# A change to a kernel

A Trainium2 kernel in raw Bass. Each change is traced through the code before it is run; then its result is given, and at the end why.

## The inputs

From the reference program:

~~~python
D_MODEL = 1024
BATCH = 1
SEQ = 1024
DEPTH = 2
DEC_BATCH = 1
DEC_SEQ = 32
PAST_LEN = 512
CHUNK = 64
N_MIXERS = 2
N_ATT = (DEPTH + N_MIXERS - 1) // N_MIXERS
N_REC = DEPTH // N_MIXERS
EPS = 1e-6
N_HEADS = 8
ATT_WIDTH = D_MODEL
HEAD_DIM = ATT_WIDTH // N_HEADS
N_KV_HEADS = 2
GROUP = N_HEADS // N_KV_HEADS
KV_WIDTH = N_KV_HEADS * HEAD_DIM
IDX_HEADS = 8
IDX_DIM = 128
MAX_SELECT = 256
QBLK = 128
ROPE_THETA = 10000.0
ATT_SCALE = HEAD_DIM ** -0.5
IDX_SCALE = (IDX_HEADS * IDX_DIM) ** -0.5
ATT_IN = 2 * ATT_WIDTH + 2 * KV_WIDTH + IDX_HEADS * IDX_DIM + IDX_DIM + IDX_HEADS
REC_HEADS = 8
REC_DK = 128
REC_DV = D_MODEL // REC_HEADS
REC_KW = REC_HEADS * REC_DK
REC_WIDTH = REC_HEADS * REC_DV
REC_IN = 2 * REC_KW + 2 * REC_WIDTH
kernel_name = 'dsa_hgrn2_streaming_step'
_drawn_inputs = setup_inputs
def setup_inputs(seed: int = 0) -> dict:
    key = jax.random.key(seed)
    ks = jax.random.split(key, 14)
    nrm = lambda kk, shape, scale: jax.random.normal(kk, shape, jnp.float32) * scale
    return {
        'x_prompt': nrm(ks[0], (BATCH, SEQ, D_MODEL), 1.0),
        'x_sample': nrm(ks[1], (DEC_BATCH, DEC_SEQ, D_MODEL), 1.0),
        'cache_k': nrm(ks[2], (N_ATT, DEC_BATCH, PAST_LEN, N_KV_HEADS, HEAD_DIM), 1.0),
        'cache_v': nrm(ks[3], (N_ATT, DEC_BATCH, PAST_LEN, N_KV_HEADS, HEAD_DIM), 1.0),
        'cache_kidx': nrm(ks[4], (N_ATT, DEC_BATCH, PAST_LEN, IDX_DIM), 1.0),
        'state_rec': nrm(ks[5], (N_REC, DEC_BATCH, REC_HEADS, REC_DK, REC_DV), 0.3),
        'norm_w': 1.0 + nrm(ks[6], (DEPTH, D_MODEL), 0.02),
        'final_norm_w': 1.0 + nrm(ks[7], (D_MODEL,), 0.02),
        'att_w_in': nrm(ks[8], (N_ATT, D_MODEL, ATT_IN), D_MODEL ** -0.5),
        'att_w_out': nrm(ks[9], (N_ATT, ATT_WIDTH, D_MODEL), ATT_WIDTH ** -0.5),
        'rec_w_in': nrm(ks[10], (N_REC, D_MODEL, REC_IN), D_MODEL ** -0.5),
        'rec_w_out': nrm(ks[11], (N_REC, REC_WIDTH, D_MODEL), REC_WIDTH ** -0.5),
        'rec_gnorm_w': 1.0 + nrm(ks[12], (N_REC, REC_HEADS, REC_DV), 0.02),
        'rec_lb_logits': nrm(ks[13], (N_REC, REC_KW), 0.5),
    }
def setup_inputs(seed=0):
    import zlib
    import numpy as np
    out = dict(_drawn_inputs(seed))
    spreads = {}
    factors = {'state_rec': 7.621, 'final_norm_w': 2.863, 'rec_gnorm_w': 5.538}
    for name, (base, spread) in spreads.items():
        noise = np.random.default_rng([zlib.crc32(name.encode()), seed]).standard_normal(out[name].shape)
        drawn = base * np.exp(spread * noise) if base else spread * noise
        out[name] = __import__('jax').numpy.asarray(drawn.astype(out[name].dtype))
    for name, factor in factors.items():
        out[name] = (out[name] * factor).astype(out[name].dtype)
    return out
~~~

## The kernel

This version passes the check below. Parts that the changes do not touch are left out, as marked.

~~~python
from contextlib import ExitStack
import numpy as np
import concourse.bass as bass
from concourse import mybir
ALU = mybir.AluOpType
ACT = mybir.ActivationFunctionType
AX = mybir.AxisListType
F32 = mybir.dt.float32
F32R = mybir.dt.float32r
BF16 = mybir.dt.bfloat16
U32 = mybir.dt.uint32
U8 = mybir.dt.uint8
P = 128
D = 1024
KT = D // P
SEQ, DEC, PAST = 1024, 32, 512
T = SEQ + DEC
NT = (T + P - 1) // P
SAMPLE = NT - 1
CW = T // 3
EPS = 1e-6
# ... lines 22 to 38 left out
REC_TILES = [(_part, _head) for _head in range(RH) for _part in (REC_F, REC_Q, REC_V, REC_Z)]
# ... lines 40 to 42 left out
def rows(t):
    return DEC if t == SAMPLE else P
def span(t):
    return slice(t * P, t * P + rows(t))
# ... lines 47 to 57 left out
def build(nc, io):
    with ExitStack() as ctx:
        def sem(name):
            return ctx.enter_context(nc.semaphore(name))
        ps = [ctx.enter_context(nc.psum_tensor(f"bank{i}", [P, 512], F32)) for i in range(4)]
        wide = ctx.enter_context(nc.psum_tensor("wide", [P, 4, 512], F32))
# ... lines 64 to 66 left out
        half = space("minus_half", [P, 1])
        stats = space("stats", [P, 3, NT])
        hi_at, lo_at, third_at = (space.at + i * BIG for i in range(3))
        rest_at = space.at + 3 * BIG
        S = dict(io=io, sem=sem, ps=ps, wide=wide, ident=ident, columns=columns, half=half, stats=stats,
# ... lines 72 to 84 left out
        S["q_dram"] = nc.dram_tensor("q_rotated", (HEADS, HD, T), F32, kind="Internal").ap()
        S["h_dram"] = nc.dram_tensor("residual", (T, D), F32, kind="Internal").ap()
        S["g_dram"] = nc.dram_tensor("gated", (RH, DV, T), F32, kind="Internal").ap()
# ... lines 88 to 125 left out
def split_normed(dve, S, layer, bank, g, t, tr_ready, count, hi_done, lo_done, act_hi_done=None):
    r = rows(t)
    dve.wait_ge(tr_ready, count)
    x = bank.rearrange("p (k q) -> p k q", k=4)[:, :, 0:r]
    w = S["columns"][:, layer, 4 * g:4 * g + 4]
    hi = S["hn_hi"][:, 4 * g:4 * g + 4, span(t)]
    if act_hi_done:
        dve.wait_ge(act_hi_done, t + 1)
    else:
        own = count if layer else t + 1
        dve.tensor_tensor(hi, x, w.unsqueeze(2).to_broadcast([P, 4, r]), ALU.mult).then_inc(hi_done, 1)
        dve.wait_ge(hi_done, own)
    for k in range(4):
        last = dve.scalar_tensor_tensor(S["hn_lo"][:, 4 * g + k, span(t)], x[:, k], w[:, k:k + 1],
                                        hi[:, k].bitcast(F32), ALU.mult, ALU.subtract)
    last.then_inc(lo_done, 1)
# ... lines 142 to 145 left out
        last = pe.matmul(out, l, r, start=n == 0, stop=n == len(passes) - 1)
    return last
def out_weights_hi(act, S, c):
    (ks, cols), n = weight_pieces()[c], c // 2
    act.copy(S["wo_hi"][n][:, ks, :], S["wo_raw"][:, ks, cols]).then_inc(S["wo_hi_done"], 1)
# ... lines 151 to 155 left out
def split_weights_hi(act, S, c):
    slot = c % W_SLOTS
    act.wait_ge(S["raw_in"][slot], 16 * (c // W_SLOTS + 1))
    act.copy(S["w_hi"][:, slot], S["w_raw"][:, slot]).then_inc(S["w_hi_done"], 1)
def split_weights_lo(pool, S, c):
    slot = c % W_SLOTS
# ... lines 162 to 173 stand in the diff
                             start=k == 0 and (x, y) == kinds[0], stop=k == KT - 1 and (x, y) == kinds[-1])
    return last
def out_bank(S, t, n):
    return S["wide"][:, 2 + t, :] if t < 2 and n == 0 else S["ps"][(2 * t + n) % 4][:]
def norm_stats_pool(pool, stats, half, t, squares_ready, count, pool_order, rstd_ready):
    r = rows(t)
    pool.wait_ge(squares_ready, count)
    pool.tensor_scalar(stats[0:r, 1, t:t + 1], stats[0:r, 0, t:t + 1], 1.0 / D, EPS, ALU.mult,
                       ALU.add).then_inc(pool_order, 1)
    pool.wait_ge(pool_order, t + 1)
    pool.tensor_tensor(stats[0:r, 2, t:t + 1], stats[0:r, 1, t:t + 1], half[0:r, :],
                       ALU.pow).then_inc(rstd_ready, 1)
def token_rows(io, t):
    if t == SAMPLE:
        return io["x_sample"][0]
    return io["x_prompt"][0, span(t), :]
def cached_keys(score):
    return score[:, 0:PAST // P * 384].rearrange("p (b c) -> p b c", b=PAST // P)
def layers(nc, S, space):
    swapped = space("swapped", [P, 3, CW])
# ... lines 194 to 196 left out
    S["signs"] = space("signs", [P, D], BF16)
# ... lines 198 to 221 left out
def input_norm(nc, S):
    io, sem, ps, wide = S["io"], S["sem"], S["ps"], S["wide"]
    stats, half, ident, columns = S["stats"], S["half"], S["ident"], S["columns"]
    ident_in, rows_in, norm_in = sem("ident_in"), sem("rows_in"), sem("norm_in")
    x_in, wv_in = [sem(f"x_in{i}") for i in range(3)], [sem(f"wv_in{i}") for i in range(2)]
    half_ready, squares_ready, mean_ready, rstd_ready = sem("half_ready"), sem("sq0"), sem("mean0"), sem("rstd0")
    columns_ready, columns_out = sem("columns_ready"), sem("columns_out")
    xn_ready, tr_ready, hi_done, lo_done = sem("xn_ready"), sem("tr_ready"), sem("hn_hi0"), sem("hn_lo0")
# ... lines 230 to 235 left out
    xin = space("xin", [P, 3, D])
    xn = space("xn", [P, 2, D])
    wv_raw, wv_lo, wv_hi = S["wv_raw"], S["wv_lo"], space("wv_hi", [P, KT, VW], F32R)
    junk = S["relu"][:].rearrange("p s c -> p (s c)")
    norm_w = S["swapped"][:].rearrange("p s c -> p (s c)")[:, 0:D]
    KV = KVH * HD
    def sync(sp):
        for t in range(NT):
            if t >= 3:
                sp.wait_ge(xn_ready, t - 2)
                sp.wait_ge(squares_ready, t - 2)
            sp.dma_start(xin[0:rows(t), t % 3, :], token_rows(io, t)).then_inc(x_in[t % 3], 16)
# ... lines 248 to 269 left out
    def scalar(act):
        def upper(t):
            for g in range(2):
                act.wait_ge(tr_ready, 2 * t + g + 1)
                act.copy(S["hn_hi"][:, 4 * g:4 * g + 4, span(t)], transposed(t, g)).then_inc(hi_done, 1)
        def value_weights(g):
            ks = slice(4 * g, 4 * g + 4)
            act.wait_ge(wv_in[g], 32)
            act.copy(wv_hi[:, ks, :], wv_raw[:, ks, :]).then_inc(wv_hi_done, 1)
        def read_v(t):
            act.wait_ge(v_ready, t + 1)
            src = wide[token_block(t)[1], 2 + t % 2, :]
            act.copy(S["v"][0:rows(t), t, :], src[:, 0:KV])
            act.mul(S["wi"][0:rows(t), t, :], src[:, KV:VW], IDX_SCALE).then_inc(v_read, 1)
        for t in range(NT):
            r = rows(t)
            act.wait_ge(x_in[t % 3], 16 * (t // 3 + 1))
            if t:
                act.wait_ge(squares_ready, t)
            act.activation(junk[0:r], xin[0:r, t % 3, :], ACT.Square,
                           accum_out=stats[0:r, 0, t:t + 1]).then_inc(squares_ready, 1)
# ... lines 291 to 299 left out
                split_weights_hi(act, S, t - FIRST_WEIGHT - 2)
        upper(NT - 1)
        for t in range(NT - 3, NT):
            read_v(t)
    def gpsimd(pool):
        pool.memset(half[:], -0.5).then_inc(half_ready, 1)
        pool.wait_ge(half_ready, 1)
        for t in range(NT):
            norm_stats_pool(pool, stats, half, t, squares_ready, t + 1, mean_ready, rstd_ready)
            if 0 <= t - FIRST_WEIGHT - 2 < W_SLOTS:
                split_weights_lo(pool, S, t - FIRST_WEIGHT - 2)
    def vector(dve):
        def scale(t):
            r = rows(t)
            dve.wait_ge(rstd_ready, t + 1)
            if t >= 2:
                dve.wait_ge(tr_ready, 2 * (t - 1))
            dve.scalar_tensor_tensor(xn[0:r, t % 2, :], xin[0:r, t % 3, :], stats[0:r, 2, t:t + 1],
                                     norm_w[0:r], ALU.mult, ALU.mult).then_inc(xn_ready, 1)
        def lower(t):
            for g in range(2):
                dve.wait_ge(hi_done, 2 * t + g + 1)
                at = slice(4 * g, 4 * g + 4)
                dve.tensor_tensor(S["hn_lo"][:, at, span(t)], transposed(t, g),
                                  S["hn_hi"][:, at, span(t)].bitcast(F32), ALU.subtract).then_inc(lo_done, 1)
        def value_weights(g):
            ks = slice(4 * g, 4 * g + 4)
# ... lines 327 to 335 left out
        for t in range(1, NT):
# ... lines 337 to 339 left out
            if t == 4:
                dve.wait_ge(columns_ready, 1)
                dve.tensor_copy(columns[:].rearrange("p l k -> p (l k)"), wide[:, 0, 0:4 * KT]).then_inc(columns_out, 1)
    def tensor(pe):
        def values(t, g):
            pe.wait_ge(lo_done, 2 * t + g + 1)
            pe.wait_ge(wv_lo_done, g + 1)
            for k in range(4 * g, 4 * g + 4):
                for x, w in ((S["hn_hi"], wv_hi), (S["hn_hi"], wv_lo), (S["hn_lo"], wv_hi)):
                    last = pe.matmul(wide[:, 2 + t % 2, 0:VW], x[:, k, token_block(t)[0]], w[:, k, :],
# ... lines 350 to 353 left out
        for t in range(NT + 1):
            if t < NT:
                r = rows(t)
                pe.wait_ge(xn_ready, t + 1)
                for g in range(2):
                    if t >= 2:
                        pe.wait_ge(lo_done, 2 * (t - 2) + g + 1)
# ... lines 361 to 364 left out
                    last.then_inc(tr_ready, 1)
            if t == 4:
                pe.wait_ge(rows_in, 48)
                pe.transpose(wide[:, 0, 0:4 * KT], by_row[:], ident[0:4 * KT, 0:4 * KT]).then_inc(columns_ready, 1)
# ... lines 369 to 378 left out
def attention_project(nc, S):
    io, sem, ps, wide, hn = S["io"], S["sem"], S["ps"], S["wide"], (S["hn_hi"], S["hn_lo"])
# ... lines 381 to 403 left out
    N = len(units)
# ... lines 405 to 412 left out
    after = {}
# ... lines 414 to 424 left out
    def rotated(i):
        kind, c, part, target = units[i]
# ... lines 427 to 429 left out
    lo_done, v_read = S["w_lo_done"], S["v_read"]
# ... lines 431 to 436 left out
    k_tr, k_out, stored, open_done = sem("k_tr"), sem("k_out"), [sem("stored0"), sem("stored1")], sem("open_done")
# ... lines 438 to 448 left out
    if True:
        def sync(sp):
# ... lines 451 to 454 left out
            def store_q(c, parts):
                for i, (kind, tile, part, head) in enumerate(units):
                    if kind == "q" and tile == c and part in parts:
                        sp.wait_ge(rope_done, n_rope[i + 1])
                        sp.dma_start(q_dram[head, :, part * CW:(part + 1) * CW],
                                     relu[:, n_q[i] % 2, 0:CW]).then_inc(q_stored[n_q[i] % 2], 16)
            def store_rows(t):
# ... lines 462 to 467 left out
                sp.dma_start(k_dst.rearrange("t h d -> t (h d)"), src[:, 0:256]).then_inc(stored[t % 2], 16)
                sp.dma_start(ki_dst, src[:, 256:384]).then_inc(stored[t % 2], 16)
# ... lines 470 to 537 left out
        def scalar(act):
# ... lines 539 to 548 left out
            def count_signs(step):
                act.wait_ge(proposed, step + 1)
                for i in SIGNED:
                    t = itiles[i]
                    act.activation(signs[0:rows(t), 0:keys(t)], score[0:rows(t), at[t]:at[t] + keys(t)], ACT.Sign,
                                   bias=bits[0:rows(t), (step + 1) % 2, i:i + 1].bitcast(F32), scale=-1.0,
                                   accum_out=counts[0:rows(t), i:i + 1]).then_inc(act_counted, 1)
# ... lines 556 to 631 left out
        def vector(dve):
# ... lines 633 to 658 left out
            def turn():
                link(dve.tensor_tensor(flat(0), counts[:, NI:2 * NI], limits[:, 0, :], ALU.is_ge))
                step(dve.tensor_scalar(flat(1), flat(0), 2.0, -1.0, ALU.mult, ALU.add))
                link(dve.tensor_tensor(flat(2), flat(0), limits[:, 2, :], ALU.mult))
                link(dve.tensor_tensor(flat(2), flat(2), limits[:, 1, :], ALU.add))
                for i, t in enumerate(itiles):
                    step(dve.tensor_scalar(sel[:, 3, i:i + 1], flat(2)[:, i:i + 1], -2.0 if i in SIGNED else -1.0,
                                           keys(t) + 1.0, ALU.mult, ALU.add))
                for i, t in enumerate(itiles):
                    r = rows(t)
                    step(dve.tensor_scalar(tile(i, t), tile(i, t), sel[0:r, 1, i:i + 1], None, ALU.mult))
                dve.wait_ge(order, n_order)
                for t in itiles:
                    close(t)
                dve.wait_ge(order, n_order)
            def count(i, t, bound, op, first):
                r = rows(t)
                dve.wait_ge(order, n_order - (i > 0))
                step(dve.tensor_scalar(marks[0:r, i % 2, 0:keys(t)], tile(i, t), bound, 0.0, op, ALU.add,
                                       accum_out=counts[0:r, first + i:first + i + 1]))
# ... lines 679 to 743 left out
def attention(nc, S):
    sem, ps, wide, pT, q_dram = S["sem"], S["ps"], S["wide"], S["pT"], S["q_dram"]
    gT, kT, v, ident = S["gT"], S["kT"], S["v"], S["ident"]
    kTs, cv, score, opened = S["kTs"], S["cv"], S["score"], S["open"]
    items = [(t, h) for t in range(NT) for h in range(HEADS)]
    N, LAG, RING = len(items), 4, 5
# ... lines 750 to 769 left out
    low = space("low", [P, 3, N])
# ... lines 771 to 780 left out
    if True:
# ... lines 782 to 868 left out
        def vector(dve):
# ... lines 870 to 875 left out
            def marking(t):
# ... lines 877 to 884 left out
                return [
                    start,
                    lambda: link(dve.tensor_scalar(above, x, bound, 0.0, ALU.is_gt, ALU.add,
                                                   accum_out=counts[0:r, i:i + 1])),
# ... lines 889 to 895 left out
            def shift(i):
# ... lines 897 to 901 left out
                dve.tensor_tensor_reduce(out=probs[0:r, i % RING, 0:n], in0=logits[0:r, i % 2, 0:n],
                                         in1=masks[t], scale=-ATT_SCALE, scalar=3.0e38, op0=ALU.add,
                                         op1=ALU.min, accum_out=low[0:r, 0, i:i + 1]).then_inc(logits_read, 1)
            def gate(g):
                t, h = items[4 * g]
                dve.wait_ge(mixed, g + 1)
                dve.tensor_tensor(gT[:, h:h + 4, span(t)],
                                  ps[2 + g % 2][:, 0:4 * rows(t)].rearrange("p (g q) -> p g q", g=4),
                                  gT[:, h:h + 4, span(t)], ALU.mult).then_inc(gated, 1)
# ... lines 911 to 913 left out
            for i in range(N + 12):
# ... lines 915 to 921 left out
                if 2 <= i <= N + 1:
                    t, h = items[i - 2]
                    dve.wait_ge(exp_done, i - 1)
                    dve.reciprocal(low[0:rows(t), 2, i - 2:i - 1], low[0:rows(t), 1, i - 2:i - 1]).then_inc(inv_done, 1)
# ... lines 926 to 933 left out
        def scalar(act):
            for i in range(N + LAG):
                if i < N:
# ... lines 937 to 939 left out
                    act.activation(probs[0:r, i % RING, 0:n], probs[0:r, i % RING, 0:n], ACT.Exp, scale=-1.0,
                                   bias=low[0:r, 0, i:i + 1], accum_out=low[0:r, 1, i:i + 1]).then_inc(exp_done, 1)
# ... lines 942 to 962 left out
def attention_out(nc, S):
    io, sem, ps, wide = S["io"], S["sem"], S["ps"], S["wide"]
    stats, half, gT, ident = S["stats"], S["half"], S["gT"], S["ident"]
    w_lo_done, x_in = S["wo_lo_done"], [sem("x2_in0"), sem("x2_in1")]
    g_hi_done, g_lo_done, shifted = sem("g_hi_done"), sem("g_lo_done"), sem("sample_rows")
    added = sem("sample_added")
    out_ready, h_ready, squares_ready = sem("out_ready"), sem("h_ready"), sem("sq1")
    mean_ready, rstd_ready, hn_scaled = sem("mean1"), sem("rstd1"), sem("hn_scaled")
    tr_ready, hi_done, lo_done, stored = sem("tr1"), sem("hn_hi1"), sem("hn_lo1"), [sem("h_stored0"), sem("h_stored1")]
    space = Space(nc, S["rest_at"])
    w_hi, w_lo = S["wo_hi"], [S["wo_lo"][:, :, n * 512:(n + 1) * 512] for n in range(2)]
    xin = Space(nc, S["marks_at"])("x_again", [P, 2, D])
    below = Space(nc, S["rest_at"] + KT * 512 * 4)
    h = below("h_rows", [P, 2, D])
    junk = below("junk1", [P, D])
    rows_s = junk[0:DEC, :]
    below.at = S["score_at"]
    g_hi = below("g_hi", [P, 2, KT, P], F32R)
    g_lo = below("g_lo", [P, 2, KT, P], F32R)
    hn = below("hn_rows", [P, D])
    assert below.at <= S["wo_at"]
    if True:
        def sync(sp):
            for t in range(NT):
                if t >= 2:
# ... lines 988 to 1003 stand in the diff
                pe.wait_ge(g_lo_done, t + 1)
                pe.wait_ge(w_lo_done, 2)
            last = output_product(pe, S, (g_hi, g_lo), (w_hi, w_lo), t, 0,
                                  range(2 * quarter, min(2 * quarter + 2, KT - t)))
            if step == 3:
                last.then_inc(out_ready, 1)
        def tensor(pe):
            for t in range(NT):
                pe.wait_ge(g_lo_done, t + 1)
                for n in range(2):
                    u = 2 * t + n
                    if u == 0:
                        continue
                    if u >= 4:
                        pe.wait_ge(h_ready, u - 3)
                    if u == 1:
                        pe.wait_ge(w_lo_done, 4)
                    output_product(pe, S, (g_hi, g_lo), (w_hi, w_lo), t, n,
                                   range(KT - 1 if u == 2 else 0, KT)).then_inc(out_ready, 1)
# ... lines 1023 to 1029 stand in the diff
                    pe.wait_ge(lo_done, 2 * (t - 1) + g + 1)
                for k in range(4):
                    kk = 4 * g + k
                    last = pe.transpose(wide[:, g, k * P:k * P + r], hn[0:r, kk * P:kk * P + P], ident[0:r, 0:r])
# ... lines 1034 to 1052 stand in the diff
                if t >= 2:
                    dve.wait_ge(stored[t % 2], 16 * (t // 2))
                    dve.wait_ge(squares_ready, t - 1)
# ... lines 1056 to 1062 stand in the diff
                        product_rows = rows_s[:, of]
                    dve.tensor_tensor(h[0:r, t % 2, of], product_rows, xin[0:r, t % 2, of], ALU.add).then_inc(h_ready, 1)
                dve.wait_ge(h_ready, 2 * t + 2)
                dve.wait_ge(rstd_ready, t + 1)
                if t:
                    dve.wait_ge(tr_ready, 2 * t)
                dve.tensor_scalar(hn[0:r, :], h[0:r, t % 2, :], stats[0:r, 2, t:t + 1], None,
                                  ALU.mult).then_inc(hn_scaled, 1)
                if t:
                    transposed(t - 1)
# ... lines 1073 to 1084 stand in the diff
                        act.wait_ge(out_ready, u + 1)
                        act.copy(rows_s[:, n * 512:(n + 1) * 512], ps[u % 4][DEC:2 * DEC, :]).then_inc(shifted, 1)
                act.wait_ge(h_ready, 2 * t + 2)
                if t:
                    act.wait_ge(squares_ready, t)
                act.activation(junk[0:r], h[0:r, t % 2, :], ACT.Square,
# ... lines 1091 to 1102 stand in the diff
    part, head = REC_TILES[c]
    return io["rec_w_in"][0].rearrange("(k p) (part c) -> part p k c", p=P, part=4)[part, :, :, head * P:(head + 1) * P]
def rec_weights_hi(act, S, c):
    slot = c % REC_SLOTS
    act.wait_ge(S["rec_raw_in"][slot], 16 * (c // REC_SLOTS + 1))
    act.copy(S["rw_hi"][:, slot], S["rw_raw"][:, slot]).then_inc(S["rec_hi_done"], 1)
# ... lines 1109 to 1113 left out
def recurrence(nc, S):
    io, sem, ps, wide, hn = S["io"], S["sem"], S["ps"], S["wide"], (S["hn_hi"], S["hn_lo"])
    g_dram, ident, columns, half = S["g_dram"], S["ident"], S["columns"], S["half"]
# ... lines 1117 to 1122 left out
    def pair_groups(level):
        return (0, 1, 2) if P >> level <= DEC else (0, 1)
    def seconds(x, level):
        return x.rearrange("... (n s m) -> ... n s m", s=2, m=P >> (level + 1))
    for p in range(RH):
# ... lines 1128 to 1136 left out
        for level in [LEVELS] + list(range(LEVELS)):
# ... lines 1138 to 1151 left out
    raw_in, lo_done = S["rec_raw_in"], S["rec_lo_done"]
    g_stored, g_in, wf_hi_done = sem("g_stored"), [sem(f"g_in{t}") for t in range(NT)], sem("wf_hi")
    wf_lo_pool, wf_lo_dve = sem("wf_lo_pool"), sem("wf_lo_dve")
    f_hi_done, f_lo_done, final_ready = sem("f_hi_done"), sem("f_lo_done"), sem("final_ready")
# ... lines 1156 to 1172 left out
    gT = space("g_head", [P, T])
# ... lines 1174 to 1187 left out
    states = space("states", [P, SAMPLE - 1, DV])
# ... lines 1189 to 1201 left out
    f_hi = [Space(nc, at)(f"f_hi{x}", [P, KT, P], F32R) for x, at in enumerate(f_at)]
    f_lo = [Space(nc, at + KT * P * 4)(f"f_lo{x}", [P, KT, P], F32R) for x, at in enumerate(f_at)]
    EARLY = RH - 1
    def f_count(t, late):
        return t + 3 if t >= 2 else 3 + t if late else t + 1
    def f_heads(t, late):
        return slice(0, RH) if t >= 2 else slice(EARLY, RH) if late else slice(0, EARLY)
# ... lines 1209 to 1230 stand in the diff
                                 start=k == 0 and x is f_hi and y == 0, stop=k == RH - 1 and y == 1)
        return last
    S.update(final_hi=final_hi, final_lo=final_lo, final_product=final_product, final_ready=final_ready, EARLY=EARLY,
             products_done=(product_ready, at["out", RH - 1, 2, None] + 1))
    def level_view(x, m):
        n = SEQ if m >= DEC else T
# ... lines 1237 to 1246 left out
    if True:
        def sync(sp):
# ... lines 1249 to 1260 left out
            def load_gated(t):
                sp.dma_start(S["gT"][:, 0:STORED, span(t)],
                             g_dram[0:STORED, :, span(t)].rearrange("h p t -> p h t")).then_inc(g_in[t], 16)
            sp.wait_ge(acc_ready, RH * PER_HEAD)
            load_weights(0)
            load_weights(1)
            sp.wait_ge(g_stored, 16 * STORED)
            load_gated(0)
            load_gated(1)
# ... lines 1270 to 1276 stand in the diff
                if i >= 4:
                    pe.wait_ge(acc_read, i - 3)
# ... lines 1279 to 1285 stand in the diff
                               [lambda n, x=x: x[:, n, part * CW:(part + 1) * CW] for x in hn])
                last.then_inc(acc_ready, 1)
            def multiply(kind, head, g, level=None):
                i = at[kind, head, g, level]
                if i >= 4:
# ... lines 1291 to 1296 left out
                for j, c in enumerate(range(cs.start, cs.stop)):
                    out = wide[0:r, i % 4, j * P:(j + 1) * P]
                    at_c = slice(c * P, c * P + r)
# ... lines 1300 to 1307 left out
                    elif kind == "state":
                        if j == 0:
                            pe.wait_ge(act_read, n_act[max(at["k_T", head, g, None], at["v_T", head, g, None]) + 1])
                        last = pe.matmul(wide[:, i % 4, j * P:(j + 1) * P], kbT[0:r, c, :], v[0:r, slot, c, :],
# ... lines 1312 to 1328 left out
                            last = pe.matmul(out, qb[:, at_c], state, start=False, stop=True)
                    else:
                        if j == 0 and g == 0:
                            pe.wait_ge(out_done, 2 * (head + 1))
                        last = pe.transpose(wide[:, i % 4, j * P:j * P + r], o[0:r, c, :], ident[0:r, 0:r])
# ... lines 1334 to 1340 stand in the diff
                for j in range(3, 9):
                    project(u + j)
                project(u + 9)
                for g in range(3):
                    multiply("v_T", p, g)
# ... lines 1346 to 1359 left out
                for level in [LEVELS] + list(range(LEVELS)):
# ... lines 1361 to 1365 left out
            for t in range(2):
                final_product(pe, t, 0, slice(0, EARLY))
            for g in range(3):
                multiply("out_T", RH - 1, g)
        def scalar(act):
            def read_projection(i):
                head, j = divmod(i, PER_HEAD)
                slot, (part, third) = head % 2, divmod(j, 3)
                function = (ACT.Sigmoid, ACT.Silu, ACT.Copy, ACT.Silu)[part]
                dst = (k[:, slot], q[:, slot], vT, zT[:, slot])[part]
                act.wait_ge(acc_ready, i + 1)
                act.activation(dst[:, third * CW:(third + 1) * CW], ps[(i + 2) % 4][:, 0:CW], function).then_inc(acc_read, 1)
            def read_product(kind, head, g, dst):
# ... lines 1379 to 1383 left out
                act.copy(dst[0:r, cs, :], src).then_inc(act_read, 1)
# ... lines 1385 to 1406 left out
            def final_weights_hi(c):
                ks, cols = weight_pieces()[c]
                act.wait_ge(wf_in[c], 16)
                act.copy(S["wf_hi"][:, ks, cols], S["wf_raw"][:, ks, cols]).then_inc(wf_hi_done, 1)
# ... lines 1411 to 1453 left out
        def gpsimd(pool):
# ... lines 1455 to 1457 left out
            def keep(head):
                pool.wait_ge(g_ready, head + 1)
                pool.tensor_scalar(k[:, head % 2, :], k[:, head % 2, :], -1.0, 1.0, ALU.mult, ALU.add).then_inc(k_ready, 1)
            def store_gated(head):
                pool.wait_ge(dve_read, n_dve[at["out_T", head, 2, None] + 1])
                pool.dma_start(g_dram[head], gT[:]).then_inc(g_stored, 16)
            keep(0)
            split(SLOTS)
            for head in range(RH):
# ... lines 1467 to 1474 left out
                pool.tensor_tensor(kb[:], kb[:], k[:, slot, :], ALU.mult).then_inc(k_scaled, 1)
                for level in range(LEVELS):
# ... lines 1477 to 1481 left out
                    pool.tensor_tensor(x, x, level_view(k[:, slot], m)[:, :, 0, :],
                                       ALU.mult).then_inc(k_scaled, 1)
# ... lines 1484 to 1486 left out
                pool.tensor_tensor(x, x, level_view(levels[:, LEVELS], 1)[:, :, 0, :],
                                   ALU.mult).then_inc(k_scaled, 1)
# ... lines 1489 to 1497 left out
                for c in range(2):
                    cs, r = ((slice(0, SAMPLE), P), (slice(SAMPLE, NT), DEC))[c]
                    pool.wait_ge(act_read, n_act[at["out", head, 1 + c, None] + 1])
                    pool.tensor_tensor(squares[0:r, cs], o[0:r, cs], o[0:r, cs], ALU.mult).then_inc(squares_done, 1)
                pool.wait_ge(sums_done, 2 * head + 2)
                pool.tensor_scalar(sums[:, 1, :], sums[:, 0, :], 1.0 / DV, EPS, ALU.mult, ALU.add).then_inc(mean_done, 1)
                pool.wait_ge(mean_done, head + 1)
                pool.tensor_tensor(sums[:, 2, :], sums[:, 1, :], half[:].to_broadcast([P, NT]),
                                   ALU.pow).then_inc(rstd_done, 1)
# ... lines 1507 to 1510 left out
            for stored in state_stored:
                pool.wait_ge(stored, 32 * (RH // 2))
        def vector(dve):
# ... lines 1514 to 1531 left out
            def gate_out(head):
                if head >= STORED:
                    dve.wait_ge(acc_ready, RH * PER_HEAD)
                for g in range(3):
# ... lines 1536 to 1540 left out
                    dve.scalar_tensor_tensor(gT[:, tokens] if head < STORED else S["gT"][:, head, tokens],
                                             wide[:, i % 4, 0:(cs.stop - cs.start) * r], columns[:, 3, head:head + 1],
                                             zT[:, head % 2, tokens], ALU.mult, ALU.mult).then_inc(dve_read, 1)
            def differences(head):
# ... lines 1545 to 1550 left out
                dve.tensor_tensor_scan(b[:, 0:T], reset[:], logs[:], 0.0, ALU.mult, ALU.add).then_inc(diff_ready, 1)
# ... lines 1552 to 1570 left out
            def scale_queries(head):
# ... lines 1572 to 1575 left out
                dve.tensor_tensor(qb[:], qb[:], q[:, slot, :], ALU.mult).then_inc(q_scaled, 1)
                for level in range(LEVELS):
# ... lines 1578 to 1580 left out
                    dve.tensor_tensor(x, x, level_view(q[:, slot], m)[:, :, 1, :], ALU.mult).then_inc(q_scaled, 1)
# ... lines 1582 to 1584 left out
                dve.tensor_tensor(x, x, level_view(levels[:, LEVELS], 1)[:, :, 1, :], ALU.mult).then_inc(q_scaled, 1)
            def forget(head):
                dve.wait_ge(acc_read, head * PER_HEAD + 3)
                dve.tensor_scalar(k[:, head % 2, :], k[:, head % 2, :], bound[:, 5, head:head + 1], bound[:, 4, head:head + 1], ALU.mult,
                                  ALU.add).then_inc(f_ready, 1)
                dve.wait_ge(f_ready, head + 1)
                dve.tensor_scalar(logs[:], k[:, head % 2, :], G_FLOOR, 1.0, ALU.max, ALU.min).then_inc(g_ready, 1)
            def carry(head):
# ... lines 1593 to 1595 left out
                for g in range(3):
# ... lines 1597 to 1599 left out
                    for j, c in enumerate(range(cs.start, cs.stop)):
                        part = wide[:, i % 4, j * P:(j + 1) * P]
# ... lines 1602 to 1616 left out
            def select_pairs(head):
                for g in range(3):
# ... lines 1619 to 1621 left out
                    part = wide[0:r, i % 4, :].rearrange("p (c x) -> p c x", x=P)[:, 0:n, 0:r]
                    dve.wait_ge(product_ready, i + 1)
                    dve.tensor_tensor(pairs[0:r, cs, 0:r], part, twos[0:r, 0:r].unsqueeze(1).to_broadcast([r, n, r]),
                                      ALU.mult).then_inc(dve_read, 1)
                before = {g: at["pairs", head, g, LEVELS] for g in range(3)}
                for level in range(LEVELS):
                    for g in pair_groups(level):
# ... lines 1629 to 1634 left out
                        part = wide[0:r, i % 4, :].rearrange("p (c x) -> p c x", x=P)[:, 0:n, 0:r]
                        part = seconds(part, level)[:, :, :, 1, :]
                        dve.wait_ge(product_ready, i + 1)
                        dve.wait_ge(dve_read, n_dve[before[g] + 1])
                        dve.copy_predicated(dst, mask.unsqueeze(1).to_broadcast([r, n, blocks, m]), part).then_inc(dve_read, 1)
                        before[g] = i
            sets = ((slice(0, SAMPLE), P), (slice(SAMPLE, NT), DEC))
            def norm_sums(head):
                for c, (cs, r) in enumerate(sets):
                    dve.wait_ge(squares_done, 2 * head + c + 1)
                    dve.tensor_reduce(sums[0:r, 0, cs], squares[0:r, cs], AX.X, ALU.add).then_inc(sums_done, 1)
            def norm(head):
                dve.wait_ge(rstd_done, head + 1)
                for c, (cs, r) in enumerate(sets):
                    n = cs.stop - cs.start
                    x = o[0:r, cs]
                    dve.tensor_tensor(x, x, sums[0:r, 2, cs].unsqueeze(2).to_broadcast([r, n, DV]),
                                      ALU.mult).then_inc(out_done, 1)
# ... lines 1653 to 1669 left out
            for t in range(2):
                final_lo(dve, t, True)
    return dict(sync=sync, tensor=tensor, scalar=scalar, gpsimd=gpsimd, vector=vector)
def final_out(nc, S):
    io, sem, ps = S["io"], S["sem"], S["ps"]
    stats, half = S["stats"], S["half"]
# ... lines 1676 to 1681 stand in the diff
    fw = space("final_w", [P, D])
    h = space("h_again", [P, 2, D])
    y = space("y", [P, 2, D])
    junk = space("junk2", [P, D])
    def sync(sp):
        S["wait_h_stored"](sp)
        sp.wait_ge(*S["products_done"])
        sp.dma_start(fw[:], io["final_norm_w"].partition_broadcast(P)).then_inc(fw_in, 16)
        for t in range(NT):
# ... lines 1691 to 1703 stand in the diff
            for n in range(2):
                u = 2 * t + n
                if u >= 4:
                    pe.wait_ge(h_ready, u - 3)
# ... lines 1708 to 1714 stand in the diff
            for n in range(2):
# ... lines 1716 to 1753 stand in the diff
INPUTS = ["x_prompt", "x_sample", "cache_k", "cache_v", "cache_kidx", "state_rec", "norm_w", "final_norm_w",
          "att_w_in", "att_w_out", "rec_w_in", "rec_w_out", "rec_gnorm_w", "rec_lb_logits"]
OUTPUTS = [("y_prompt", (1, SEQ, D)), ("y_sample", (1, DEC, D)), ("k_prompt", (1, 1, SEQ, KVH, HD)),
           ("v_prompt", (1, 1, SEQ, KVH, HD)), ("kidx_prompt", (1, 1, SEQ, 128)),
           ("state_rec_prompt", (1, 1, RH, DK, DV)), ("k_sample", (1, 1, DEC, KVH, HD)),
           ("v_sample", (1, 1, DEC, KVH, HD)), ("kidx_sample", (1, 1, DEC, 128)),
           ("state_rec_sample", (1, 1, RH, DK, DV))]
def shape_constants():
    pos = np.concatenate([np.arange(SEQ), PAST + np.arange(DEC)]).astype(np.float32)
# ... lines 1763 to 1766 left out
    for i, t in enumerate(range(2, NT)):
        for p in range(P):
            n = KEYS_S if t == SAMPLE else BLK * ((t * P + p) // BLK + 1)
            k = SEL_SAMPLE if t == SAMPLE else SEL_PROMPT
# ... lines 1771 to 1779 left out
def kernel(**inputs):
# ... lines 1781 to 1783 left out
    arrays, io = {}, {}
    given = {name: np.ascontiguousarray(inputs[name]) for name in INPUTS}
    given.update(shape_constants())
    for name, a in given.items():
        arrays[f"in_{name}"] = a
        io[name] = nc.dram_tensor(f"in_{name}", a.shape, mybir.dt.from_np(a.dtype), kind="ExternalInput").ap()
    for name, shape in OUTPUTS:
        io[name] = nc.dram_tensor(f"out_{name}", shape, F32, kind="ExternalOutput").ap()
# ... lines 1792 to 1794 left out
~~~

## The check

Each version is built for the chip and then run in the instruction-level simulator with its race detector on. The run must end, and the outputs must be finite and agree with the reference within bounds. A version can fail by a data race, a semaphore race, a deadlock, NaN or inf, wrong values, a read of memory that it has not written, or a refusal by the build. The simulator fills memory that was never written with NaN and refuses most reads of bytes that still belong to an earlier tile.

## Change 1, to the kernel above

~~~diff
--- before.py
+++ after.py
@@ -162,12 +162,13 @@
     pool.wait_ge(S["w_hi_done"], c + 1)
     pool.tensor_tensor(S["w_lo"][:, slot], S["w_raw"][:, slot], S["w_hi"][:, slot].bitcast(F32),
                        ALU.subtract).then_inc(S["w_lo_done"], 1)
+OUT_ORDER = [0, 1, 2, SAMPLE] + list(range(3, SAMPLE))
 def token_block(t):
     return (slice(T - P, T), slice(P - DEC, P)) if t == SAMPLE else (span(t), slice(0, P))
 def weight_pieces():
     return [(slice(4 * g, 4 * g + 4), slice(512 * n, 512 * (n + 1))) for n in range(2) for g in range(2)]
 def output_product(pe, S, g_parts, w_parts, t, n, chunks):
-    kinds = ((0, 0), (0, 1)) if t == SAMPLE else ((0, 0), (0, 1), (1, 0))
+    kinds = ((0, 0), (0, 1)) if OUT_ORDER[t] == SAMPLE else ((0, 0), (0, 1), (1, 0))
     for k in chunks:
         for x, y in kinds:
             last = pe.matmul(out_bank(S, t, n), g_parts[x][:, t % 2, k, :], w_parts[y][n][:, k, :],
@@ -988,16 +989,18 @@
                     sp.wait_ge(h_ready, 2 * (t - 1))
                 if t == 0:
                     sp.wait_ge(*S["marks_read"])
-                sp.dma_start(xin[0:rows(t), t % 2, :], token_rows(io, t)).then_inc(x_in[t % 2], 16)
-                if t == SAMPLE:
+                sp.dma_start(xin[0:rows(OUT_ORDER[t]), t % 2, :], token_rows(io, OUT_ORDER[t])).then_inc(x_in[t % 2], 16)
+                if t == NT - 1:
                     sp.wait_ge(g_lo_done, NT)
                     for c in range(REC_SLOTS):
                         sp.dma_start(S["rw_raw"][:, c], rec_weights(io, c)).then_inc(S["rec_raw_in"][c], 16)
                 if t >= 1:
                     sp.wait_ge(h_ready, 2 * t)
-                    sp.dma_start(S["h_dram"][span(t - 1), :], h[0:rows(t - 1), (t - 1) % 2, :]).then_inc(stored[(t - 1) % 2], 16)
+                    store_h(sp, t - 1)
             sp.wait_ge(h_ready, 2 * NT)
-            sp.dma_start(S["h_dram"][span(SAMPLE), :], h[0:DEC, SAMPLE % 2, :]).then_inc(stored[SAMPLE % 2], 16)
+            store_h(sp, NT - 1)
+        def store_h(sp, t):
+            sp.dma_start(S["h_dram"][span(OUT_ORDER[t]), :], h[0:rows(OUT_ORDER[t]), t % 2, :]).then_inc(stored[t % 2], 16)
         def early_out(pe, step):
             t, quarter = divmod(step, 4)
             if quarter == 0:
@@ -1023,7 +1026,7 @@
                 if t >= 1:
                     turn(pe, t - 1)
         def turn(pe, t):
-            r = rows(t)
+            r = rows(OUT_ORDER[t])
             pe.wait_ge(hn_scaled, t + 1)
             for g in range(2):
                 if t >= 1:
@@ -1034,19 +1037,19 @@
                 last.then_inc(tr_ready, 1)
         def split_gated_lo(dve, t):
             dve.wait_ge(g_hi_done, t + 1)
-            low = g_hi[:, t % 2, :, DEC:2 * DEC] if t == SAMPLE else g_lo[:, t % 2]
-            dve.tensor_tensor(low, gT[:, :, span(t)], g_hi[:, t % 2, :, 0:rows(t)].bitcast(F32),
+            low = g_hi[:, t % 2, :, DEC:2 * DEC] if OUT_ORDER[t] == SAMPLE else g_lo[:, t % 2]
+            dve.tensor_tensor(low, gT[:, :, span(OUT_ORDER[t])], g_hi[:, t % 2, :, 0:rows(OUT_ORDER[t])].bitcast(F32),
                               ALU.subtract).then_inc(g_lo_done, 1)
         def split_gated_hi(act, t):
             if t >= 2:
                 act.wait_ge(out_ready, 2 * (t - 1))
-            act.copy(g_hi[:, t % 2, :, 0:rows(t)], gT[:, :, span(t)]).then_inc(g_hi_done, 1)
+            act.copy(g_hi[:, t % 2, :, 0:rows(OUT_ORDER[t])], gT[:, :, span(OUT_ORDER[t])]).then_inc(g_hi_done, 1)
         def vector(dve):
             def transposed(t):
                 for g in range(2):
-                    split_normed(dve, S, 1, wide[:, g, :], g, t, tr_ready, 2 * t + g + 1, hi_done, lo_done)
+                    split_normed(dve, S, 1, wide[:, g, :], g, OUT_ORDER[t], tr_ready, 2 * t + g + 1, hi_done, lo_done)
             for t in range(NT):
-                r = rows(t)
+                r = rows(OUT_ORDER[t])
                 if 2 <= t + 1 < NT:
                     split_gated_lo(dve, t + 1)
                 dve.wait_ge(x_in[t % 2], 16 * (t // 2 + 1))
@@ -1056,7 +1059,7 @@
                 for n in range(2):
                     of, product_rows = slice(n * 512, (n + 1) * 512), out_bank(S, t, n)[0:r, :]
                     dve.wait_ge(out_ready, 2 * t + n + 1)
-                    if t == SAMPLE:
+                    if OUT_ORDER[t] == SAMPLE:
                         dve.tensor_tensor(xin[0:r, t % 2, of], product_rows, xin[0:r, t % 2, of], ALU.add).then_inc(added, 1)
                         dve.wait_ge(added, n + 1)
                         dve.wait_ge(shifted, n + 1)
@@ -1073,12 +1076,13 @@
             transposed(NT - 1)
         def scalar(act):
             for t in range(NT):
-                r = rows(t)
+                r = rows(OUT_ORDER[t])
                 if 2 <= t + 1 < NT:
                     split_gated_hi(act, t + 1)
-                if t == SAMPLE:
+                if t == NT - 1:
                     for c in range(REC_SLOTS):
                         rec_weights_hi(act, S, c)
+                if OUT_ORDER[t] == SAMPLE:
                     act.wait_ge(squares_ready, t)
                     for n in range(2):
                         u = 2 * t + n
@@ -1091,12 +1095,12 @@
                                accum_out=stats[0:r, 0, t:t + 1]).then_inc(squares_ready, 1)
         def gpsimd(pool):
             for t in range(NT):
-                if t == SAMPLE:
+                if t == NT - 1:
                     for c in range(REC_SLOTS):
                         rec_weights_lo(pool, S, c)
                 norm_stats_pool(pool, stats, half, t, squares_ready, t + 1, mean_ready, rstd_ready)
     S["early_out"], S["split_gated_hi"], S["split_gated_lo"] = early_out, split_gated_hi, split_gated_lo
-    S["turn_sample"], S["hn_lo1"], S["out_read"], S["sample_read"] = lambda pe: turn(pe, SAMPLE), lo_done, h_ready, shifted
+    S["turn_last"], S["hn_lo1"], S["out_read"], S["sample_read"] = lambda pe: turn(pe, NT - 1), lo_done, h_ready, shifted
     S["h_stored"], S["out_done"] = stored, out_ready
     return dict(sync=sync, tensor=tensor, scalar=scalar, gpsimd=gpsimd, vector=vector)
 def rec_weights(io, c):
@@ -1209,22 +1213,24 @@
     def final_hi(act, t, late):
         of = f_heads(t, late)
         act.wait_ge(dve_read, n_dve[at["out_T", RH - 1 if late else RH - 2, 2, None] + 1])
-        act.wait_ge(g_in[t], 16)
+        tile = OUT_ORDER[t]
+        act.wait_ge(g_in[tile], 16)
         if t >= 2:
             act.wait_ge(final_ready, 2 * (t - 1))
-        act.copy(f_hi[t % 2][:, of, 0:rows(t)], S["gT"][:, of, span(t)]).then_inc(f_hi_done, 1)
+        act.copy(f_hi[t % 2][:, of, 0:rows(tile)], S["gT"][:, of, span(tile)]).then_inc(f_hi_done, 1)
     def final_lo(dve, t, late):
         of = f_heads(t, late)
         dve.wait_ge(f_hi_done, f_count(t, late))
-        low = f_hi[t % 2][:, of, DEC:2 * DEC] if t == SAMPLE else f_lo[t % 2][:, of]
-        dve.tensor_tensor(low, S["gT"][:, of, span(t)], f_hi[t % 2][:, of, 0:rows(t)].bitcast(F32),
+        tile = OUT_ORDER[t]
+        low = f_hi[t % 2][:, of, DEC:2 * DEC] if tile == SAMPLE else f_lo[t % 2][:, of]
+        dve.tensor_tensor(low, S["gT"][:, of, span(tile)], f_hi[t % 2][:, of, 0:rows(tile)].bitcast(F32),
                           ALU.subtract).then_inc(f_lo_done, 1)
     def final_product(pe, t, n, heads):
         w_n = [x[:, :, n * 512:(n + 1) * 512] for x in (S["wf_hi"], S["wf_lo"])]
         if (t, n) in ((0, 0), (0, 1)):
             pe.wait_ge(wf_lo_dve if n else wf_lo_pool, 2)
         pe.wait_ge(f_lo_done, f_count(t, heads.stop == RH))
-        kinds = ((f_hi, 0), (f_hi, 1)) if t == SAMPLE else ((f_hi, 0), (f_lo, 0), (f_hi, 1))
+        kinds = ((f_hi, 0), (f_hi, 1)) if OUT_ORDER[t] == SAMPLE else ((f_hi, 0), (f_lo, 0), (f_hi, 1))
         for k in range(heads.start, heads.stop):
             for x, y in kinds:
                 last = pe.matmul(ps[(2 * t + n) % 4][:], x[t % 2][:, k, :], w_n[y][:, k, :],
@@ -1270,7 +1276,7 @@
             load_weights(2)
             load_weights(3)
             for t in range(2, NT):
-                load_gated(t)
+                load_gated(OUT_ORDER[t])
         def tensor(pe):
             def project(i):
                 c, part = divmod(i, 3)
@@ -1279,7 +1285,7 @@
                 else:
                     pe.wait_ge(S["out_read"], 2 * SAMPLE - 1 + i)
                 if i < 3:
-                    pe.wait_ge(S["hn_lo1"], 2 * (((part + 1) * CW + P - 1) // P))
+                    pe.wait_ge(S["hn_lo1"], (6, 14, 2 * NT)[part])
                 if part == 0:
                     pe.wait_ge(lo_done, c + 1)
                 last = product(pe, ps[(i + 2) % 4][:, 0:CW], [lambda n, x=x: x[:, c % SLOTS, n, :] for x in w],
@@ -1334,7 +1340,7 @@
                 last.then_inc(product_ready, 1)
             project(0)
             project(1)
-            S["turn_sample"](pe)
+            S["turn_last"](pe)
             project(2)
             for p in range(RH):
                 u = p * PER_HEAD
@@ -1676,6 +1682,7 @@
     final_hi, final_lo, final_product, out_ready = (S[n] for n in ("final_hi", "final_lo", "final_product", "final_ready"))
     fw_in, h_in, shifted = sem("fw_in"), [sem("h_in0"), sem("h_in1")], sem("sample_rows2")
     h_ready, squares_ready, added = sem("h2_ready"), sem("sq2"), sem("sample_added2")
+    last_mean = sem("last_mean")
     mean_ready, rstd_ready, y_ready, stored = sem("mean2"), sem("rstd2"), sem("y_ready"), [sem("y_stored0"), sem("y_stored1")]
     space = Space(nc, S["levels_at"])
     rows_s = space("sample_rows_f", [DEC, D])
@@ -1691,13 +1698,17 @@
             if t >= 2:
                 sp.wait_ge(y_ready, t - 1)
                 sp.wait_ge(squares_ready, t - 1)
-            sp.dma_start(h[0:rows(t), t % 2, :], S["h_dram"][span(t), :]).then_inc(h_in[t % 2], 16)
+            tile = OUT_ORDER[t]
+            sp.dma_start(h[0:rows(tile), t % 2, :], S["h_dram"][span(tile), :]).then_inc(h_in[t % 2], 16)
             if t >= 1:
                 sp.wait_ge(y_ready, t)
-                sp.dma_start(y_rows(io, t - 1), y[0:rows(t - 1), (t - 1) % 2, :]).then_inc(stored[(t - 1) % 2], 16)
-        sp.wait_ge(y_ready, NT)
-        sp.dma_start(y_rows(io, SAMPLE), y[0:DEC, SAMPLE % 2, :]).then_inc(stored[SAMPLE % 2], 16)
-        sp.wait_ge(stored[0], 16 * ((NT + 1) // 2))
+                last = OUT_ORDER[t - 1]
+                sp.dma_start(y_rows(io, last), y[0:rows(last), (t - 1) % 2, :]).then_inc(stored[(t - 1) % 2], 16)
+        for n in range(2):
+            of = slice(n * 512, (n + 1) * 512)
+            sp.wait_ge(y_ready, NT + n)
+            sp.dma_start(y_rows(io, OUT_ORDER[NT - 1])[:, of], y[:, (NT - 1) % 2, of]).then_inc(stored[(NT - 1) % 2], 16)
+        sp.wait_ge(stored[0], 16 * ((NT + 1) // 2 + 1))
         sp.wait_ge(stored[1], 16 * (NT // 2))
     def tensor(pe):
         for t in range(NT):
@@ -1708,7 +1719,7 @@
                 final_product(pe, t, n, slice(S["EARLY"] if t < 2 and n == 0 else 0, RH)).then_inc(out_ready, 1)
     def vector(dve):
         for t in range(NT):
-            r = rows(t)
+            r = rows(OUT_ORDER[t])
             if 2 <= t + 1 < NT:
                 final_lo(dve, t + 1, True)
             dve.wait_ge(h_in[t % 2], 16 * (t // 2 + 1))
@@ -1716,38 +1727,57 @@
                 product_rows = ps[(2 * t + n) % 4][0:r, :]
                 half_row = h[0:r, t % 2, n * 512:(n + 1) * 512]
                 dve.wait_ge(out_ready, 2 * t + n + 1)
-                if t == SAMPLE:
+                if OUT_ORDER[t] == SAMPLE:
                     dve.tensor_tensor(half_row, product_rows, half_row, ALU.add).then_inc(added, 1)
                     dve.wait_ge(added, n + 1)
                     dve.wait_ge(shifted, n + 1)
                     product_rows = rows_s[:, n * 512:(n + 1) * 512]
                 dve.tensor_tensor(half_row, product_rows, half_row, ALU.add).then_inc(h_ready, 1)
             dve.wait_ge(h_ready, 2 * t + 2)
+            if t == NT - 1:
+                dve.wait_ge(mean_ready, NT)
+                dve.wait_ge(squares_ready, NT + 1)
+                dve.scalar_tensor_tensor(stats[:, 1, t:t + 1], stats[:, 2, t:t + 1], 1.0 / D, stats[:, 1, t:t + 1],
+                                         ALU.mult, ALU.add).then_inc(last_mean, 1)
             dve.wait_ge(rstd_ready, t + 1)
             if t >= 2:
                 dve.wait_ge(stored[t % 2], 16 * (t // 2))
             if t == 0:
                 dve.wait_ge(fw_in, 16)
-            dve.scalar_tensor_tensor(y[0:r, t % 2, :], h[0:r, t % 2, :], stats[0:r, 2, t:t + 1], fw[0:r, :],
-                                     ALU.mult, ALU.mult).then_inc(y_ready, 1)
+            for of in [slice(0, D)] if t < NT - 1 else [slice(0, 512), slice(512, D)]:
+                dve.scalar_tensor_tensor(y[0:r, t % 2, of], h[0:r, t % 2, of], stats[0:r, 2, t:t + 1], fw[0:r, of],
+                                         ALU.mult, ALU.mult).then_inc(y_ready, 1)
     def scalar(act):
         for t in range(NT):
-            r = rows(t)
+            r = rows(OUT_ORDER[t])
             if 2 <= t + 1 < NT:
                 final_hi(act, t + 1, True)
-            if t == SAMPLE:
+            if OUT_ORDER[t] == SAMPLE:
                 for n in range(2):
                     u = 2 * t + n
                     act.wait_ge(out_ready, u + 1)
                     act.copy(rows_s[:, n * 512:(n + 1) * 512], ps[u % 4][DEC:2 * DEC, :]).then_inc(shifted, 1)
+            if t == NT - 1:
+                act.wait_ge(squares_ready, t)
+                for n in range(2):
+                    of = slice(n * 512, (n + 1) * 512)
+                    act.wait_ge(h_ready, 2 * t + n + 1)
+                    act.activation(junk[:, of], h[:, t % 2, of], ACT.Square,
+                                   accum_out=stats[:, 2 * n, t:t + 1]).then_inc(squares_ready, 1)
+                continue
             act.wait_ge(h_ready, 2 * t + 2)
             if t:
                 act.wait_ge(squares_ready, t)
             act.activation(junk[0:r], h[0:r, t % 2, :], ACT.Square,
                            accum_out=stats[0:r, 0, t:t + 1]).then_inc(squares_ready, 1)
     def gpsimd(pool):
-        for t in range(NT):
+        for t in range(NT - 1):
             norm_stats_pool(pool, stats, half, t, squares_ready, t + 1, mean_ready, rstd_ready)
+        last = slice(NT - 1, NT)
+        pool.wait_ge(squares_ready, NT)
+        pool.tensor_scalar(stats[:, 1, last], stats[:, 0, last], 1.0 / D, EPS, ALU.mult, ALU.add).then_inc(mean_ready, 1)
+        pool.wait_ge(last_mean, 1)
+        pool.tensor_tensor(stats[:, 2, last], stats[:, 1, last], half[:], ALU.pow).then_inc(rstd_ready, 1)
     return dict(sync=sync, tensor=tensor, scalar=scalar, gpsimd=gpsimd, vector=vector)
 def y_rows(io, t):
     return io["y_sample"][0] if t == SAMPLE else io["y_prompt"][0, span(t), :]
~~~

### Trace

1. Hunks in order.
- `OUT_ORDER = [0, 1, 2, 8, 3, 4, 5, 6, 7]`: step t handles tile `OUT_ORDER[t]`; NT = 9, SAMPLE = 8.
- `output_product`: `kinds` by tile; `g_hi`, `g_lo`, `out_bank`.
- `attention_out` sync: `xin` loads and `store_h` by tile; `rw_raw` loads stay at step 8.
- `turn`, `split_gated_lo/hi`, `transposed`, vector: rows and spans by tile; `wide[:, g]`, `hn_hi/lo`, `added`, `shifted`.
- scalar: `rows_s` copies move to step 3. gpsimd: `norm_stats_pool(..., t, ...)` keeps the step.
- `turn_last` replaces `turn_sample`.
- `final_hi/lo/product`, `load_gated`: by tile; `g_in[tile]`.
- `project`: `hn_lo1` counts (6, 14, 18).
- `final_out`: `h`, `y` by tile; step 8 split in halves; new `last_mean`; `stats[:, 2, 8]` reused.

2. `output_product` at the sample step. Step 3 uses `g_hi[:, 1]`, all 128 columns; act writes 0:32, dve 32:64, and columns 64:128 hold step 1's data. Banks are `ps[2]`, `ps[3]` (u = 6, 7). Rows 64:128 of the product are unread. Steps 0 and 1 remain tiles 0 and 1, so `early_out` is unaffected. Step 5 rewrites `g_hi[:, 1]` after `out_ready` ≥ 8, which follows the PE reads, themselves behind `g_lo_done` ≥ 4.

3. `norm_stats_pool` row counts. It computes `r = rows(t)` from the step, and both callers pass the step. `input_norm` wrote `stats[:, :, 0:8]` on 128 rows and column 8 on rows 0:32 only.
- Step 3 (sample tile): act writes `stats[0:32, 0, 3]`; pool works on 128 rows; rows 32:128 hold `input_norm`'s finite values for tile 3. dve reads `stats[0:32, 2, 3]`. No fault.
- Step 5 (tile 4): 128 rows on all three engines.
- Step 8 (tile 7) in `attention_out`: act has r = 128 and writes `stats[0:128, 0, 8]`. Pool has `rows(8)` = 32 and writes `stats[0:32, 1, 8]` and `stats[0:32, 2, 8]`. dve has r = 128: `dve.tensor_scalar(hn[0:r, :], h[0:r, t % 2, :], stats[0:r, 2, t:t + 1], None, ALU.mult)`.
Who writes `stats[32:128, 2, 8]` before this read? Among printed lines, only `final_out`'s new step 8, which comes later. No memset of `stats` is printed; lines 64 to 66, 72 to 84 and 88 to 125 are left out. On the printed lines, 96 partitions of this scalar operand are read unwritten, on every schedule. The NaN fill would then pass into `hn[32:128]`, `hn_hi/lo` tokens 928 to 1023, and the recurrence.

4. `junk` against `rows_s = junk[0:DEC, :]` in `attention_out`. At step 3 act waits `squares_ready` ≥ 3 before the copies, so step 2's Square is complete. Step 3's Square into `junk[0:32]` waits `h_ready` ≥ 8, raised by the dve adds that read `rows_s`. Step 4's Square waits `squares_ready` ≥ 4. Ordered both ways.

5. PSUM at step 3. Act reads `ps[2][32:64]` while dve reads `ps[2][0:32]`: quadrants 1 and 0. The Trainium skill, PSUM — Partial Sum Buffer, states that different quadrants of one bank may be accessed together. New question: PE reuses `ps[2]` at u = 10, now after the act copy. It waits `h_ready` ≥ 7; that increment follows `dve.wait_ge(shifted, n + 1)`, so the copy is complete. For u = 11, `h_ready` ≥ 8 follows `shifted` ≥ 2. `shifted` and `added` count 1, 2 only once.

6. Stores and `h` slots. `store_h(sp, t - 1)` waits `h_ready` ≥ 2t. `stored[0]` gets steps 0, 2, 4, 6, 8 and `stored[1]` steps 1, 3, 5, 7, as before. `store_h` is defined after `sync` but before `sync` is called. Step 5 writes `h[:, 1]` after `stored[1]` ≥ 32 (steps 1 and 3). The counts hold.

7. `split_normed` with `OUT_ORDER[t]`. Layer is 1, so `own = count`, still by step; the tile sets only `r` and `span`. `turn` at step 3 transposes 32 rows into `wide[:, g, k*128:k*128+32]`, which `x[..., 0:r]` matches.

8. `project` waits. CW = 352. Part 0 covers tokens 0:352, tiles 0 to 2, steps 0 to 2, count 6. Part 1 covers 352:704, tiles 2 to 5; tile 5 is step 6, count 14. Part 2 needs tile 7, step 8, count 18. The passing formula gave 6, 12, 18; 14 reflects the inserted sample step. Can PE reach 14 before `turn_last`? dve runs `transposed(6)` in step 7 after `tr_ready` ≥ 14, given by `turn(6)` at PE step 7. `project(1)` also waits `out_read` ≥ 16. dve step 8 needs `tr_ready` ≥ 16 from `turn(7)`, issued earlier. No cycle.

9. `load_gated` order 0, 1, 2, 8, 3 to 7: one semaphore per tile, and `final_hi` waits `g_in[tile]`. At step 3 `f_hi[1]` columns 64:128 hold step 1's data. Step 5 overwrites after `final_ready` ≥ 8, behind `f_lo_done` ≥ `f_count(3)` = 6. Sound.

10. `final_out` step 3. `rows_s` has its own space. Bank reuse at u = 10 waits `h_ready` ≥ 7, behind `shifted`, as in step 5. Pool reads stale finite rows 32:128 of column 3; dve uses 0:32.

11. `final_out` step 8. Act waits `squares_ready` ≥ 8, then writes sums to `stats[:, 0, 8]` (count 9) and `stats[:, 2, 8]` (count 10). Pool waits 9 and writes `stats[:, 1, 8]` (`mean_ready` 9). dve waits `mean_ready` ≥ 9 and `squares_ready` ≥ 10, adds the second half, raises `last_mean`. Pool then overwrites `stats[:, 2, 8]` (`rstd_ready` 9), after act's write and dve's read. All 128 rows are written first here. The two Squares are back to back on act with disjoint `junk` columns and separate accumulator columns. Banks: act reads only SBUF. `stats` operands start at partition 0, legal for dve and pool.

12. Final stores. `y_ready` reaches 8 after step 7, then 9 and 10; sync waits 9 and 10. `stored[0]` gets 4 + 2 DMAs = 96 = 16·(5 + 1); `stored[1]` gets 64. dve's wait `stored[0]` ≥ 64 at step 8 precedes both half stores, so only steps 0 to 6 can meet it.

13. Weighing. The one fault is step 3's read of `stats[32:128, 2, 8]` at step 8 of `attention_out`, certain on every schedule unless an unprinted line fills `stats`. The change handled the row count of the last step in `final_out` but not in `attention_out`. The first event is a read of never-written SBUF; NaN in `hn` follows from it and is the alternative report, and a hidden fill would turn it into wrong values. The forecast is a failure by an unwritten read.

Verdict before the run: it reads memory that it has not written, or goes out of bounds (chance of passing: 3 in 100).

### Result

The version read memory that it had not written, or went out of bounds.

~~~text
RuntimeError: Attempt to read data for sbuf tensor stats_52 (id: 9) accessed memory that's partially uninitialized
~~~

## Trying a fix

Step 3 found this: the message's stats_52 is `stats`, left partially uninitialized in partitions 32 to 127 of column 8. The repair tried here gives `norm_stats_pool` the tile's row count while keeping its step column; the helper still serves `input_norm`, and `final_out` has the same mismatch at step 3.

~~~diff
--- before.py
+++ after.py
@@ -177,6 +177,6 @@
 def out_bank(S, t, n):
     return S["wide"][:, 2 + t, :] if t < 2 and n == 0 else S["ps"][(2 * t + n) % 4][:]
-def norm_stats_pool(pool, stats, half, t, squares_ready, count, pool_order, rstd_ready):
-    r = rows(t)
+def norm_stats_pool(pool, stats, half, t, squares_ready, count, pool_order, rstd_ready, tile=None):
+    r = rows(t if tile is None else tile)
     pool.wait_ge(squares_ready, count)
     pool.tensor_scalar(stats[0:r, 1, t:t + 1], stats[0:r, 0, t:t + 1], 1.0 / D, EPS, ALU.mult,
@@ -1099,5 +1099,5 @@
                     for c in range(REC_SLOTS):
                         rec_weights_lo(pool, S, c)
-                norm_stats_pool(pool, stats, half, t, squares_ready, t + 1, mean_ready, rstd_ready)
+                norm_stats_pool(pool, stats, half, t, squares_ready, t + 1, mean_ready, rstd_ready, OUT_ORDER[t])
     S["early_out"], S["split_gated_hi"], S["split_gated_lo"] = early_out, split_gated_hi, split_gated_lo
     S["turn_last"], S["hn_lo1"], S["out_read"], S["sample_read"] = lambda pe: turn(pe, NT - 1), lo_done, h_ready, shifted
@@ -1773,5 +1773,5 @@
     def gpsimd(pool):
         for t in range(NT - 1):
-            norm_stats_pool(pool, stats, half, t, squares_ready, t + 1, mean_ready, rstd_ready)
+            norm_stats_pool(pool, stats, half, t, squares_ready, t + 1, mean_ready, rstd_ready, OUT_ORDER[t])
         last = slice(NT - 1, NT)
         pool.wait_ge(squares_ready, NT)
~~~

Step 8 of `attention_out` now computes all 128 rows of column 8, from sums that act wrote on 128 rows, so `hn` reads only written statistics. Step 3 handles 32 rows of `stats` on act, pool and dve. No semaphore count or space total moves. The risk is a fault hidden until now: `g_lo` is used at the last step again, and its overlap with left-out weight buffers cannot be seen. A pass is the likelier outcome. Chance of passing: 83 in 100.

The patched version passed the check.

The pass confirms that the last step's statistics needed pool's full row count, and that no hidden fault stops the check; the patched version was not run on a chip. The patch cures the fault: it adds no wait and gives up no part of the change. The `final_out` edit only trims pool's step 3 from 128 rows to 32, which held finite values before, and no run tested it alone. The forecast's risk over `g_lo` guessed at left-out lines.

## Why change 1 failed

The rule comes from the code and the check: every byte of a scalar operand such as `stats[0:r, 2, t:t + 1]` must have been written before it is read, on each partition that the instruction takes, by one writer or by several. Before the change, step 8 was the sample tile, so act, pool and dve all used 32 rows there, and `rows(t)` taken from the step was also the tile's row count.

A chip would be harmed too (not run): tokens 928 to 1023 would be scaled by leftover SBUF bytes in place of their inverse RMS.

The trace in hindsight. Step 3 decided it. It miscounts in saying "both callers": `norm_stats_pool` has three, in `input_norm`, `attention_out` and `final_out`, and all three pass the loop index. Step 3 rested on left-out lines for the absence of a fill of `stats`; the message settles that no fill covers all the bytes read, and that the unwritten read is reported before any NaN. Step 2's remark on `early_out` and step 8's no-cycle argument also leaned partly on unprinted lines, such as the callers of `early_out` and the definition of `product`. The patched version keeps those lines, the counts (6, 14, 18) and the split last step of `final_out` unchanged, so those checks hold in the simulator. The trace named no second fault, and the run of the patched version showed none.

To carry over. When a change separates the loop step from the tile index, check every helper that derives a row count or span from its index argument, including helpers the diff does not touch. Compare writer rows with reader rows at the steps where the short tile moved from and moved to.
